# Renumbering of the weight ring's load positions, and a new spread of the retrieval and gate steps over the peer bodies

A Trainium2 kernel in raw Bass, reviewed for correctness before it was run.

## The reference

~~~python
import math, functools
import jax, jax.numpy as jnp
from jax import lax
import numpy as np
D_MODEL = 1024
BATCH = 1
SEQ = 1024
DEPTH = 1
DEC_BATCH = 8
DEC_SEQ = 4
PAST_LEN = 4096
PAGE_SIZE = 128
N_META = 16
POOL_WIDTH = D_MODEL // 2
POOL_WINDOWS = (2, 4, 8, 16)
POOL_GROUPS = len(POOL_WINDOWS)
POOL_GROUP_DIM = POOL_WIDTH // POOL_GROUPS
POOL_STATE = max(POOL_WINDOWS) - 1
HEAD_DIM = 64
N_HEADS = (D_MODEL // 2) // HEAD_DIM
N_KV_HEADS = 2
GROUP = N_HEADS // N_KV_HEADS
WINDOW = 128
ATTN_BLOCK = 128
ATTN_SCALE = HEAD_DIM ** -0.5
NUM_BUCKETS = 32
MAX_DISTANCE = 128
Q_DIM = N_HEADS * HEAD_DIM
KV_DIM = N_KV_HEADS * HEAD_DIM
OFF_Q = POOL_WIDTH
OFF_K = OFF_Q + Q_DIM
OFF_V = OFF_K + KV_DIM
OFF_GA = OFF_V + KV_DIM
OFF_GB = OFF_GA + D_MODEL
IN_DIM = OFF_GB + D_MODEL
PEER_HEADS = 8
N_KEYS = 128
N_EXPERTS = N_KEYS * N_KEYS
PEER_TOPK = 16
PEER_QDIM = 256
PEER_HALF = PEER_QDIM // 2
PEER_BLOCK = 128
ALPHA = (2 * DEPTH) ** 0.25
BETA = (8 * DEPTH) ** -0.25
LN_EPS = 1e-5
kernel_name = 'hybrid_pool_swa_peer_step'
def layer_norm(x, g, b):
    xf = x.astype(jnp.float32)
    mu = jnp.mean(xf, axis=-1, keepdims=True)
    var = jnp.mean(jnp.square(xf - mu), axis=-1, keepdims=True)
    return ((xf - mu) * lax.rsqrt(var + LN_EPS) * g + b).astype(x.dtype)
def rel_bucket(dist):
    n = jnp.maximum(dist, 0)
    max_exact = NUM_BUCKETS // 2
    large = max_exact + (jnp.log(jnp.maximum(n, max_exact).astype(jnp.float32) / max_exact)
                         / math.log(MAX_DISTANCE / max_exact)
                         * (NUM_BUCKETS - max_exact)).astype(jnp.int32)
    large = jnp.minimum(large, NUM_BUCKETS - 1)
    return jnp.where(n < max_exact, n, large)
def rel_bias(table, dist):
    b = table[rel_bucket(dist)].astype(jnp.float32)
    b = jnp.moveaxis(b, -1, 0)
    return b.reshape(N_KV_HEADS, GROUP, *dist.shape)
def sink_softmax(s, sink):
    sk = sink.astype(jnp.float32).reshape(N_KV_HEADS, GROUP, 1, 1)
    m = jnp.maximum(jnp.max(s, axis=-1, keepdims=True), sk)
    e = jnp.exp(s - m)
    return e / (jnp.sum(e, axis=-1, keepdims=True) + jnp.exp(sk - m))
def pool_mixer(p_new, p_prev, pos0, w_pool_mix, pool_scale):
    B, S, _ = p_new.shape
    ext = jnp.concatenate([p_prev, p_new], axis=1)
    cs = jnp.cumsum(ext.astype(jnp.float32), axis=1)
    cs = jnp.concatenate([jnp.zeros_like(cs[:, :1]), cs], axis=1)
    end = cs[:, POOL_STATE + 1:]
    pos = pos0 + jnp.arange(S)
    outs = []
    for g, w in enumerate(POOL_WINDOWS):
        sl = slice(g * POOL_GROUP_DIM, (g + 1) * POOL_GROUP_DIM)
        start = cs[:, POOL_STATE + 1 - w:POOL_STATE + 1 - w + S, sl]
        cnt = jnp.minimum(w, pos + 1).astype(jnp.float32)[None, :, None]
        outs.append((end[..., sl] - start) / cnt)
    pooled = jnp.stack(outs, axis=2) - p_new.reshape(B, S, POOL_GROUPS, POOL_GROUP_DIM).astype(jnp.float32)
    mixed = jnp.einsum('bsgc,gcd->bsgd', pooled.astype(p_new.dtype), w_pool_mix).reshape(B, S, POOL_WIDTH)
    return mixed * pool_scale, ext[:, -POOL_STATE:]
def swa_prompt(q, k, v, sink, rel_table):
    B, T = q.shape[:2]
    pad = (-T) % ATTN_BLOCK
    Tp = T + pad
    nb = Tp // ATTN_BLOCK
    padf = lambda a: jnp.pad(a, ((0, 0), (pad, 0), (0, 0), (0, 0)))
    qb = padf(q).reshape(B, nb, ATTN_BLOCK, N_KV_HEADS, GROUP, HEAD_DIM)
    kb = padf(k).reshape(B, nb, ATTN_BLOCK, N_KV_HEADS, HEAD_DIM)
    vb = padf(v).reshape(B, nb, ATTN_BLOCK, N_KV_HEADS, HEAD_DIM)
    shift = lambda a: jnp.concatenate([jnp.zeros_like(a[:, :1]), a[:, :-1]], axis=1)
    kk = jnp.concatenate([shift(kb), kb], axis=2)
    vv = jnp.concatenate([shift(vb), vb], axis=2)
    qi = jnp.arange(ATTN_BLOCK)[:, None]
    kj = jnp.arange(2 * ATTN_BLOCK)[None, :]
    dist = ATTN_BLOCK + qi - kj
    kpos = (jnp.arange(nb)[:, None] - 1) * ATTN_BLOCK + jnp.arange(2 * ATTN_BLOCK)[None, :] - pad
    mask = ((dist >= 0) & (dist < WINDOW))[None] & (kpos >= 0)[:, None, :]
    bias = rel_bias(rel_table, dist)
    s = jnp.einsum('bnqkgd,bnskd->bnkgqs', qb, kk).astype(jnp.float32) * ATTN_SCALE + bias
    s = jnp.where(mask[None, :, None, None], s, -jnp.inf)
    p = sink_softmax(s, sink)
    o = jnp.einsum('bnkgqs,bnskd->bnqkgd', p.astype(vv.dtype), vv).reshape(B, Tp, Q_DIM)[:, pad:]
    w = min(WINDOW, T)
    return o, k[:, -w:], v[:, -w:]
def swa_sample(q, k, v, ck, cv, sink, rel_table, pos0):
    B, S = q.shape[:2]
    W = ck.shape[1]
    kk = jnp.concatenate([ck, k], axis=1)
    vv = jnp.concatenate([cv, v], axis=1)
    qpos = pos0 + jnp.arange(S)
    kpos = jnp.concatenate([pos0 - W + jnp.arange(W), qpos])
    dist = qpos[:, None] - kpos[None, :]
    mask = (dist >= 0) & (dist < WINDOW)
    bias = rel_bias(rel_table, dist)
    qg = q.reshape(B, S, N_KV_HEADS, GROUP, HEAD_DIM)
    s = jnp.einsum('bqkgd,bskd->bkgqs', qg, kk).astype(jnp.float32) * ATTN_SCALE + bias
    s = jnp.where(mask, s, -jnp.inf)
    p = sink_softmax(s, sink)
    o = jnp.einsum('bkgqs,bskd->bqkgd', p.astype(vv.dtype), vv).reshape(B, S, Q_DIM)
    return o, kk[:, -W:], vv[:, -W:]
def peer(x, w_query, sub_keys, expert_u, expert_v):
    B, T, D = x.shape
    n = B * T
    pad = (-n) % PEER_BLOCK
    xt = jnp.pad(x.reshape(n, D), ((0, pad), (0, 0))).reshape(-1, PEER_BLOCK, D)
    def block(xb):
        q = (xb @ w_query).reshape(PEER_BLOCK, PEER_HEADS, 2, PEER_HALF)
        sc = jnp.einsum('thcd,hcnd->thcn', q, sub_keys).astype(jnp.float32)
        top_s, top_i = lax.top_k(sc, PEER_TOPK)
        cand = top_s[:, :, 0, :, None] + top_s[:, :, 1, None, :]
        cand_idx = top_i[:, :, 0, :, None] * N_KEYS + top_i[:, :, 1, None, :]
        best_s, best_j = lax.top_k(cand.reshape(PEER_BLOCK, PEER_HEADS, -1), PEER_TOPK)
        idx = jnp.take_along_axis(cand_idx.reshape(PEER_BLOCK, PEER_HEADS, -1), best_j, axis=-1)
        gate = jax.nn.softmax(best_s, axis=-1)
        u = jnp.take(expert_u, idx, axis=0)
        h = jax.nn.gelu(jnp.einsum('td,thkd->thk', xb, u).astype(jnp.float32), approximate=False)
        wgt = (gate * h).astype(xb.dtype)
        return jnp.einsum('thk,thkd->td', wgt, jnp.take(expert_v, idx, axis=0))
    y = lax.map(block, xt).reshape(-1, D)[:n]
    return y.reshape(B, T, D)
def layer_step(x, pool_prev, pos0, attn_fn, w_in, w_pool_mix, pool_scale, w_up_pool, w_up_attn,
               w_out, ln1_g, ln1_b, peer_w_query, peer_sub_keys, peer_u, peer_v, ln2_g, ln2_b):
    B, T, _ = x.shape
    z = x @ w_in
    p = z[..., :OFF_Q]
    q = z[..., OFF_Q:OFF_K].reshape(B, T, N_HEADS, HEAD_DIM)
    k = z[..., OFF_K:OFF_V].reshape(B, T, N_KV_HEADS, HEAD_DIM)
    v = z[..., OFF_V:OFF_GA].reshape(B, T, N_KV_HEADS, HEAD_DIM)
    g_pool = jax.nn.sigmoid(z[..., OFF_GA:OFF_GB])
    g_attn = jax.nn.sigmoid(z[..., OFF_GB:])
    pool_out, pool_state = pool_mixer(p, pool_prev, pos0, w_pool_mix, pool_scale)
    attn_out, k_state, v_state = attn_fn(q, k, v)
    m = g_pool * (pool_out @ w_up_pool) + g_attn * (attn_out @ w_up_attn)
    x = layer_norm(ALPHA * x + m @ w_out, ln1_g, ln1_b)
    x = layer_norm(ALPHA * x + peer(x, peer_w_query, peer_sub_keys, peer_u, peer_v), ln2_g, ln2_b)
    return x, k_state, v_state, pool_state
def setup_inputs(seed: int = 0) -> dict:
    key = jax.random.key(seed)
    ks = jax.random.split(key, 24)
    nrm = lambda k, shape, scale: jax.random.normal(k, shape, jnp.float32) * scale
    w_cache = min(WINDOW, PAST_LEN)
    return {
        'x_prompt': nrm(ks[0], (BATCH, SEQ, D_MODEL), 1.0),
        'x_sample': nrm(ks[1], (DEC_BATCH, DEC_SEQ, D_MODEL), 1.0),
        'cache_k': nrm(ks[2], (DEPTH, DEC_BATCH, w_cache, N_KV_HEADS, HEAD_DIM), 1.0),
        'cache_v': nrm(ks[3], (DEPTH, DEC_BATCH, w_cache, N_KV_HEADS, HEAD_DIM), 1.0),
        'state_pool': nrm(ks[4], (DEPTH, DEC_BATCH, POOL_STATE, POOL_WIDTH), 1.0),
        'meta_tokens': nrm(ks[5], (N_META, D_MODEL), 1.0),
        'rel_bias_table': nrm(ks[6], (NUM_BUCKETS, N_HEADS), 0.5),
        'w_in': nrm(ks[7], (DEPTH, D_MODEL, IN_DIM), D_MODEL ** -0.5),
        'w_pool_mix': nrm(ks[8], (DEPTH, POOL_GROUPS, POOL_GROUP_DIM, POOL_GROUP_DIM), POOL_GROUP_DIM ** -0.5),
        'pool_scale': 1.0 + nrm(ks[9], (DEPTH, POOL_WIDTH), 0.1),
        'attn_sinks': nrm(ks[10], (DEPTH, N_HEADS), 1.0),
        'w_up_pool': nrm(ks[11], (DEPTH, POOL_WIDTH, D_MODEL), POOL_WIDTH ** -0.5),
        'w_up_attn': nrm(ks[12], (DEPTH, Q_DIM, D_MODEL), Q_DIM ** -0.5),
        'w_out': nrm(ks[13], (DEPTH, D_MODEL, D_MODEL), BETA * D_MODEL ** -0.5),
        'ln1_g': 1.0 + nrm(ks[14], (DEPTH, D_MODEL), 0.02),
        'ln1_b': nrm(ks[15], (DEPTH, D_MODEL), 0.02),
        'peer_w_query': nrm(ks[16], (DEPTH, D_MODEL, PEER_HEADS * PEER_QDIM), D_MODEL ** -0.5),
        'peer_sub_keys': nrm(ks[17], (DEPTH, PEER_HEADS, 2, N_KEYS, PEER_HALF), PEER_HALF ** -0.5),
        'peer_u': nrm(ks[18], (DEPTH, N_EXPERTS, D_MODEL), D_MODEL ** -0.5),
        'peer_v': nrm(ks[19], (DEPTH, N_EXPERTS, D_MODEL), BETA),
        'ln2_g': 1.0 + nrm(ks[20], (DEPTH, D_MODEL), 0.02),
        'ln2_b': nrm(ks[21], (DEPTH, D_MODEL), 0.02),
    }
def reference(x_prompt, x_sample, cache_k, cache_v, state_pool, meta_tokens, rel_bias_table, w_in,
              w_pool_mix, pool_scale, attn_sinks, w_up_pool, w_up_attn, w_out, ln1_g, ln1_b,
              peer_w_query, peer_sub_keys, peer_u, peer_v, ln2_g, ln2_b):
    B = x_prompt.shape[0]
    meta = jnp.broadcast_to(meta_tokens.astype(x_prompt.dtype)[None], (B, N_META, D_MODEL))
    xp = jnp.concatenate([meta, x_prompt], axis=1)
    xs = x_sample
    kps, vps, sps, kss, vss, sss = [], [], [], [], [], []
    for l in range(DEPTH):
        lw = (w_in[l], w_pool_mix[l], pool_scale[l], w_up_pool[l], w_up_attn[l], w_out[l],
              ln1_g[l], ln1_b[l], peer_w_query[l], peer_sub_keys[l], peer_u[l], peer_v[l],
              ln2_g[l], ln2_b[l])
        attn_p = functools.partial(swa_prompt, sink=attn_sinks[l], rel_table=rel_bias_table)
        pool_zero = jnp.zeros((B, POOL_STATE, POOL_WIDTH), xp.dtype)
        xp, kp, vp, sp = layer_step(xp, pool_zero, 0, attn_p, *lw)
        attn_s = functools.partial(swa_sample, ck=cache_k[l], cv=cache_v[l], sink=attn_sinks[l],
                                   rel_table=rel_bias_table, pos0=PAST_LEN)
        xs, ksm, vsm, ssm = layer_step(xs, state_pool[l], PAST_LEN, attn_s, *lw)
        kps.append(kp); vps.append(vp); sps.append(sp)
        kss.append(ksm); vss.append(vsm); sss.append(ssm)
    return (xp[:, N_META:], xs, jnp.stack(kps), jnp.stack(vps), jnp.stack(sps),
            jnp.stack(kss), jnp.stack(vss), jnp.stack(sss))
_drawn_inputs = setup_inputs
def setup_inputs(seed=0):
    import zlib
    import numpy as np
    out = dict(_drawn_inputs(seed))
    spreads = {}
    factors = {'meta_tokens': 2.724, 'attn_sinks': 8.0, 'ln2_g': 2.948, 'ln2_b': 2.748}
    for name, (base, spread) in spreads.items():
        noise = np.random.default_rng([zlib.crc32(name.encode()), seed]).standard_normal(out[name].shape)
        drawn = base * np.exp(spread * noise) if base else spread * noise
        out[name] = __import__('jax').numpy.asarray(drawn.astype(out[name].dtype))
    for name, factor in factors.items():
        out[name] = (out[name] * factor).astype(out[name].dtype)
    return out
~~~

## The kernel before

This version passed the check below.

Parts that the change does not touch are left out, as marked.

~~~python
from contextlib import ExitStack
from functools import partial
import concourse.bass as bass
from concourse import mybir
F32 = mybir.dt.float32
I32 = mybir.dt.int32
U32 = mybir.dt.uint32
ALU = mybir.AluOpType
ACT = mybir.ActivationFunctionType
AX = mybir.AxisListType
P = 128
D = 1024
DC = D // P
GROUPS = 4
BLK = 2
GN = BLK * P
META = 16
SAMP = 32
SEQS = 8
DSEQ = 4
X0 = META + SAMP
COLS = X0 + GN
HD = 64
HPK = 4
WIN = 128
HIST = 16
PSTATE = 15
SCALE = HD ** -0.5
ALPHA = 2.0 ** 0.25
EPS = 1e-5
NEG = -1e30
HEADS = 8
TOPK = 16
SLOTS = HEADS * TOPK
RING = 8
BODY = 2 * RING
BATCH = 4
BODIES = SLOTS // BODY
PE_SLOTS = [k for k in range(BODY) if k % BATCH != BATCH - 1]
PE_TILES = RING - RING // BATCH
DVE_TILES = RING // BATCH
QUARTERS = P // SAMP
WR = 4
POS_K, POS_V, POS_IN, POS_UP, POS_OUT, POS_QRY, POS_END = 0, 1, 4, 28, 36, 44, 60
HOLES = (2, 3)
UNITS = POS_END - len(HOLES)
N_IN = POS_UP - POS_IN
N_UP = POS_OUT - POS_UP
N_OUT = POS_QRY - POS_OUT
N_QRY = POS_END - POS_QRY
FIRST_OVER_B = 2048 // (SAMP + GN)
PROJ = 2 + N_IN
def ordinal(pos):
    return pos if pos < HOLES[0] else pos - len(HOLES)
def loads_upto(pos):
    return sum(1 for n in range(pos % WR, pos + 1, WR) if n not in HOLES)
LOADS = [loads_upto(POS_END - WR + s) for s in range(WR)]
def wait(eng, sem, value):
    if not isinstance(value, int) or value > 0:
        eng.wait_ge(sem, value)
def hold(eng, sem, value):
    eng.wait_ge(sem, value)
    eng.nop(nofuse=True)
def nth(g, b):
    return b + 1 if isinstance(g, int) and g == 0 else g * BLK + (b + 2)
def first(g):
    return isinstance(g, int) and g == 0
def batches(half):
    n = BODY // BATCH // 2
    return range(2 * n) if half is None else range(half * n, half * n + n)
QUERY_STEPS = ((0, 1, -1, -2), (2, 3, -3, -4))
def layer_kernel(nc, xT, xT_extra, x_rows, xs_rows, w_a, w_q, uv, table, sinks, sink_rows, w_mix, pool_scale,
                 ln1_g, ln1_b, ln2_g, ln2_b, ckT, cv_rows, cache_v, stT,
                 ident_c, flip_c, onehot_c, linemask_c, sel_c, smask_c, iota_c, sel4_c,
                 line_scratch, score_scratch, y_prompt, y_sample, k_prompt, v_prompt, pool_prompt, k_sample, v_sample, pool_sample):
    with ExitStack() as ctx:
        def sb(name, shape, dt=F32):
            return ctx.enter_context(nc.sbuf_tensor(name, shape, dt))
        def sem(name):
            return ctx.enter_context(nc.semaphore(name))
# ... lines 81 to 89 left out
        ln2b = sb("ln2b", [P, D])
        wring = sb("wring", [P, WR, D + P])
        xm = sb("xm", [P, DC, COLS])
        poolT = sb("poolT", [P, 4, HIST + GN])
# ... lines 94 to 112 left out
        acc_v = sb("acc_v", [P, D])
        idxn = sb("idxn", [P, BLK, SLOTS], I32)
        idxc = sb("idxc", [P, BLK, SLOTS], I32)
        idx4 = sb("idx4", [P, SLOTS // QUARTERS], I32)
        gaten = sb("gaten", [P, BLK, SLOTS])
        gatec = sb("gatec", [P, BLK, SLOTS])
        gate4 = sb("gate4", [P, SLOTS // QUARTERS])
# ... lines 120 to 167 left out
        S = [att[:, 0:1024], att[:, 1024:2048]]
        PT = att[:, 2048:3072]
# ... lines 170 to 172 left out
        pj = [ctx.enter_context(nc.psum_tensor(f"pj{n}", [P, 512], F32)) for n in range(2)]
        acc = ctx.enter_context(nc.psum_tensor("acc", [P, D], F32))
        wide = [ctx.enter_context(nc.psum_tensor(f"wide{n}", [P, D], F32)) for n in range(2)]
# ... lines 176 to 180 left out
        bias_ps, bias_sb, sbias_ps, sbias_sb = sem("bias_ps"), sem("bias_sb"), sem("sbias_ps"), sem("sbias_sb")
        w_in_sem = [sem(f"w_tile{n}") for n in range(WR)]
        xt_in = sem("xt_in")
        xr_in = sem("xr_in")
        xs_in = sem("xs_in")
        ln1_in = sem("ln1_in")
        unit_done = sem("unit_done")
        proj_evac = sem("proj_evac")
        gate_sig = sem("gate_sig")
# ... lines 190 to 203 left out
        x4_in = sem("x4_in")
        carried = sem("carried")
        idx_ready = sem("idx_ready")
        gathered = [sem(f"gathered{n}") for n in range(RING)]
        slot_free = sem("slot_free")
        vslot_free = sem("vslot_free")
        accv_ready = sem("accv_ready")
        dot_done, gelu_done, w_ready, diag_done = sem("dot_done"), sem("gelu_done"), sem("w_ready"), sem("diag_done")
        acc_done, acc_read = sem("acc_done"), sem("acc_read")
        ln2_var, ln2_std, y_ready = sem("ln2_var"), sem("ln2_std"), sem("y_ready")
        y_out = [sem(f"y_out{n}") for n in range(BLK)]
        ys_out = sem("ys_out")
        states_out = sem("states_out")
        early_out = sem("early_out")
        N_CONSTS = 9
        EARLY_STORES = 14
        def lo(g, width):
            return 0 if first(g) else width
        block = ctx.enter_context(nc.Block())
        @block.sync
        def _(sp):
            for dst, src in ((ident[:, :], ident_c), (iota[:, :], iota_c),
                             (sink[:, :], sinks.partition_broadcast(P)), (wmix[:, :, :], w_mix),
                             (pscale[:, :], pool_scale), (ln2g[:, :], ln2_g.partition_broadcast(P)),
                             (ln2b[:, :], ln2_b.partition_broadcast(P)), (flip, flip_c), (sel4[:, :], sel4_c)):
                sp.dma_start(dst, src).then_inc(consts, 16)
            def load_unit(g, pos, it=0):
                before = pos - WR if pos - WR not in HOLES else pos - 2 * WR
                if before >= 0:
                    wait(sp, unit_done, g * UNITS + it * WR + (ordinal(before) + 1))
                elif not first(g):
                    wait(sp, unit_done, g * UNITS + (ordinal(before + POS_END) + 1 - UNITS))
                s = pos % WR
                if pos >= POS_QRY:
                    dst, src = wring[:, s, :], w_q[bass.ds(it * WR + (pos - POS_QRY), 1)]
                else:
                    dst, src = wring[:, s, 0:D], w_a[bass.ds(it * WR + ordinal(pos), 1)]
                sp.dma_start(dst, src.rearrange("o p f -> (o p) f")).then_inc(w_in_sem[s], 16)
            def load_loop(g, pos, n):
                with nc.sync.Fori(0, n // WR) as it:
                    for k in range(WR):
                        load_unit(g, pos + k, it)
            def load_first(g):
                wait(sp, unit_done, g * UNITS)
                if first(g):
                    sp.dma_start(xm[:, :, 0:X0], xT_extra).then_inc(xt_in, 16)
                    sp.dma_start(xm[:, :, X0:COLS], xT[0]).then_inc(xt_in, 16)
                else:
                    sp.dma_start(xm[:, :, X0:COLS],
                                 xT[bass.ds(g, 1)].rearrange("o p c n -> (o p) c n")).then_inc(xt_in, 16)
                for pos in (POS_K, POS_V, POS_IN + 2, POS_IN + 3):
                    load_unit(g, pos)
            def load_rest(g):
                load_unit(g, POS_IN)
                load_unit(g, POS_IN + 1)
                load_loop(g, POS_IN + WR, N_IN - WR)
                for b in range(BLK):
                    wait(sp, cur_ready[b], g)
                    sp.dma_start(x1n[:, b, :],
                                 x_rows[bass.ds(g * BLK + b, 1)].rearrange("o p d -> (o p) d")).then_inc(xr_in, 16)
                load_loop(g, POS_UP, N_UP)
                wait(sp, o_ready, g * 4 + 4)
                wait(sp, s_pt, 2)
                sp.dma_start(ln1g, ln1_g.partition_broadcast(P)).then_inc(ln1_in, 16)
                sp.dma_start(ln1b, ln1_b.partition_broadcast(P)).then_inc(ln1_in, 16)
                load_loop(g, POS_OUT, N_OUT)
                if not first(g):
                    store_block(g, 0)
                load_loop(g, POS_QRY, N_QRY)
            def store_block(g, b):
                wait(sp, y_ready, (g - 1) * BLK + (b + 1))
                dst = y_prompt[bass.ds((g - 1) * BLK + b, 1)].rearrange("o p d -> (o p) d")
                sp.dma_start(dst, x1c[:, b, :]).then_inc(y_out[b], 16)
            for dst, src in ((onehot[0:32], onehot_c), (lmask[0:HEADS], linemask_c), (tab[0:32], table),
                             (sel[0:DSEQ], sel_c)):
                sp.dma_start(dst, src).then_inc(bias_in, 16)
            sp.wait_ge(line_sb, 1)
            sp.dma_start(line_scratch, line[0:HEADS]).then_inc(line_st, 16)
            sp.wait_ge(line_st, 16)
            window = bass.AP(line_scratch.tensor, 0, [[1, P], [384, HEADS], [1, 2 * P]])
            sp.dma_start(att[:, 0:2048].rearrange("p (h j) -> p h j", h=HEADS), window).then_inc(line_ld, 16)
            for s in range(SEQS):
                sp.dma_start(kX[:, s, 0:WIN], ckT[:, s, :]).then_inc(early_in, 16)
# ... lines 287 to 299 left out
            for c in range(4):
                sp.dma_start(pool_sample[:, c], sPool[:, c, :, DSEQ:DSEQ + PSTATE]).then_inc(early_out, 16)
            sp.wait_ge(sc_evac, N_QRY)
            sp.dma_start(score_scratch, sScores).then_inc(early_out, 16)
            sp.wait_ge(x1_ready, BLK + 1)
# ... lines 305 to 322 left out
            for q in range(QUARTERS):
                rows = slice(SAMP * q, SAMP * (q + 1))
                sp.dma_start(idx4[rows, :], idxn[0:SAMP, 0, n * q:n * (q + 1)]).then_inc(samp_in, 16)
                sp.dma_start(gate4[rows, :], gaten[0:SAMP, 0, n * q:n * (q + 1)]).then_inc(samp_in, 16)
            for b in range(BLK):
                store_block(GROUPS, b)
# ... lines 329 to 364 left out
        def _(act):
# ... lines 366 to 370 left out
            def evac(g, n, src, dst, also=()):
                act.wait_ge(unit_done, g * UNITS + (n + 1))
                for s, d in also:
                    nc.scalar.activation(d, s, copy)
# ... lines 375 to 381 left out
            def gate_units(g, units):
                for c in units:
                    if c == FIRST_OVER_B and not first(g):
                        act.wait_ge(cur_ready[1], g)
                    evac(g, 10 + c, pj[c % 2][:, META if first(g) else X0:COLS], gates[:, c, lo(g, SAMP):])
            def attention_output(g, i):
                b, kv = divmod(i, 2)
                act.wait_ge(pt_ready, g * 4 + (i + 1))
                wait(act, o_ready, g * 4 + i)
                nc.scalar.activation(PT, wide[1][:, :], copy).then_inc(pt_evac, 1)
                act.wait_ge(o_ready, g * 4 + (i + 1))
# ... lines 393 to 463 left out
            def queries(g, it, half):
                for k in QUERY_STEPS[half]:
                    if k >= 0:
                        act.wait_ge(qry_ready, g * N_QRY + it * WR + (k + 1))
                        nc.scalar.activation(qyT[:, k % 2, lo(g, SAMP):],
                                             pj[k % 2][:, META if first(g) else X0:COLS], copy)\
                            .then_inc(qry_evac, 1)
                    else:
                        u = -k - 1
                        act.wait_ge(unit_done, g * UNITS + it * WR + (ordinal(POS_QRY) + u + 1))
                        ps = wide[u // 2][:, (u % 2) * 512:(u % 2) * 512 + 384]
                        if first(g):
                            nc.scalar.activation(sScores[:, bass.ds(it * (WR * P) + u * P, P)],
                                                 ps[0:SAMP, 256:384], copy)
                        nc.scalar.activation(big[:, bass.ds(it * (WR * P) + u * P, P)], ps[:, 0:P], copy)
                        nc.scalar.activation(big[:, bass.ds(it * (WR * P) + (2048 + u * P), P)], ps[:, P:2 * P],
                                             copy).then_inc(sc_evac, 1)
            def gate_exp(gate, count):
# ... lines 482 to 499 left out
            def rounds(g, body):
# ... lines 501 to 509 left out
                for i in range(4):
                    body(0, 2 + i, 0)
                    if i == 0 and not first(g):
                        gate_exp(gaten[:, 1, :], g * BLK)
                    exps(g, i)
                    gate_units(g, range(4 * i, 4 * i + 2))
# ... lines 516 to 526 left out
                body(0, 7, 1)
                if not first(g):
                    copy_sum((g - 1) * BLK, x1c[:, 0, :])
                body(1, 0, 0)
                if not first(g):
                    norm2((g - 1) * BLK)
                body(1, 0, 1)
# ... lines 534 to 539 left out
                x1_transposes(g)
                with nc.scalar.Fori(0, N_QRY // WR) as it:
                    for half in range(2):
                        body(1, it + 2, half)
                        queries(g, it, half)
                body(1, 6, 0)
                body(1, 6, 1)
                gate_exp(gaten[:, 0, :], g * BLK + 1)
                body(1, 7, 0)
                body(1, 7, 1)
                if not first(g):
                    copy_sum((g - 1) * BLK + 1, x1c[:, 1, :])
                    norm2((g - 1) * BLK + 1)
# ... lines 553 to 557 left out
            slots(n, 1)
            gate_exp(gaten[:, 1, :], GROUPS * BLK)
            slots(n, 2)
            with nc.scalar.Fori(3, BODIES - 1) as it:
                slots(n, it)
            gate_exp(gaten[0:SAMP, 0, :], GROUPS * BLK + 1)
            slots(n, BODIES - 1)
            copy_sum(n, x1c[:, 0, :])
# ... lines 566 to 576 left out
        def _(pe):
            mm = nc.tensor.matmul
            def unit_in(g, pos, it=None):
                s = pos % WR
                v = g * (16 * LOADS[s]) + 16 * loads_upto(pos)
                pe.wait_ge(w_in_sem[s], v if it is None else v + it * 16)
                return wring[:, s, 0:D].rearrange("p (c n) -> p c n", c=DC)
            def chunk(g, pos, ps, c0, need=None, it=None):
                w = unit_in(g, pos, it)
                for c in range(DC):
                    m = mm(ps[:, c0:COLS], w[:, c, :], xm[:, c, c0:COLS], start=(c == 0), stop=(c == DC - 1))
# ... lines 588 to 603 left out
            def attention_scores(g, i):
                b, kv = divmod(i, 2)
                rows = slice(HD * kv, HD * kv + HD)
                if i == 0:
                    pe.wait_ge(proj_evac, g * PROJ + 10)
                    wait(pe, sc_evac, g * N_QRY)
                else:
                    pe.wait_ge(o_evac, g * 4 + i)
# ... lines 612 to 632 left out
            def gate_units(g, units):
                for c in units:
                    pe.wait_ge(proj_evac, g * PROJ + (10 + c - 1))
                    chunk(g, POS_IN + 8 + c, pj[c % 2], META if first(g) else X0).then_inc(unit_done, 1)
            def sample_attention():
                pe.wait_ge(sq_ready, 1)
# ... lines 639 to 669 left out
            def units_k_v(g):
                pe.wait_ge(xt_in, 32 if first(g) else g * 16 + 32)
                wait(pe, qry_evac, g * N_QRY)
                chunk(g, POS_K, pj[0], lo(g, X0)).then_inc(unit_done, 1)
                w = unit_in(g, POS_V)
                parts = [(pj[1][:, b * P:(b + 1) * P], X0 + b * P, X0 + (b + 1) * P) for b in range(BLK)]
                if first(g):
                    parts += [(pj[1][0:SAMP, 256:384], META, X0), (pj[1][0:META, 384:512], 0, META)]
                for out, a, z in parts:
                    for c in range(DC):
                        m = mm(out, xm[:, c, a:z], w[:, c, :], start=(c == 0), stop=(c == DC - 1))
                m.then_inc(unit_done, 1)
            def units_pool(g, chunks):
                for n in chunks:
                    pe.wait_ge(proj_evac, g * PROJ + (n + 1))
                    chunk(g, POS_IN + n, pj[n % 2], lo(g, X0)).then_inc(unit_done, 1)
            def units_q(g, chunks):
                for n in range(4 + chunks[0], 4 + chunks[-1] + 1):
                    pe.wait_ge(proj_evac, g * PROJ + (n + 1))
                    chunk(g, POS_IN + n, pj[n % 2], META if first(g) else X0).then_inc(unit_done, 1)
            def mix(g):
                c0 = META if first(g) else X0
# ... lines 692 to 702 left out
            def ups(g, it, half):
                c0 = META if first(g) else X0
                for k in (2 * half, 2 * half + 1):
                    w = unit_in(g, POS_UP + k, it)
                    pe.wait_ge(up_read, g * N_UP + it * WR + (k + 1))
                    pa, pb = (pj[0], pj[1]) if k % 2 == 0 else (wide[1][:, 0:512], wide[1][:, 512:1024])
                    for ps, w0, src in ((pa, 0, pooled), (pb, 4, qT)):
                        for c in range(4):
                            m = mm(ps[:, c0:COLS], w[:, w0 + c, :], src[:, c, lo(g, SAMP):],
                                   start=(c == 0), stop=(c == 3))
                    m.then_inc(unit_done, 1)
            def outs(g, it):
                hold(pe, m_ready, g * N_UP + N_UP)
                for k in range(WR):
                    s = (POS_OUT + k) % WR
                    unit_in(g, POS_OUT + k, it)
                    w = wring[:, s, 0:D].rearrange("p (c n) -> p c n", c=4)
                    for b in range(BLK + first(g)):
                        full = wide[b] if b < BLK else acc
# ... lines 722 to 724 left out
                        for c in range(4):
                            m = mm(out, xm[:, (k % 2) * 4 + c, a:a + rows], w[:, c, :],
                                   start=(k % 2 == 0 and c == 0), stop=(k % 2 == 1 and c == 3))
                    m.then_inc(unit_done, 1)
            def x1_transposes(g):
                for b in range(BLK + first(g)):
                    pe.wait_ge(x1_ready, nth(g, b))
                    for c in range(DC):
                        if b < BLK:
                            m = mm(wide[b][:, c * P:(c + 1) * P], x1n[:, b, c * P:(c + 1) * P], ident[:, :],
                                   is_transpose=True, start=True, stop=True)
                        else:
                            m = mm(acc[:, c * SAMP:(c + 1) * SAMP], x1s[:, c * P:(c + 1) * P],
                                   ident[0:SAMP, 0:SAMP], is_transpose=True, start=True, stop=True)
                    m.then_inc(xt_ready, 1)
                hold(pe, xt_evac, nth(g, BLK - 1) + first(g))
            def queries(g, it, half):
                for k in QUERY_STEPS[half]:
                    if k >= 0:
                        if k >= 2:
                            pe.wait_ge(qry_evac, g * N_QRY + it * WR + (k - 1))
                        else:
                            wait(pe, qry_evac, g * N_QRY + it * WR)
                        chunk(g, POS_QRY + k, pj[k % 2], META if first(g) else X0, it=it).then_inc(qry_ready, 1)
                    else:
                        u = -k - 1
                        pe.wait_ge(qry_evac, g * N_QRY + it * WR + (u + 1))
                        wait(pe, sc_evac, g * N_QRY + it * WR)
                        keys = wring[:, u, D:D + P]
                        ps = wide[u // 2][:, (u % 2) * 512:(u % 2) * 512 + 384]
                        for b in range(BLK):
                            m = mm(ps[:, b * P:(b + 1) * P], qyT[:, u % 2, SAMP + b * P:SAMP + (b + 1) * P],
                                   keys, start=True, stop=True)
                        if first(g):
                            m = mm(ps[0:SAMP, 256:384], qyT[:, u % 2, 0:SAMP], keys, start=True, stop=True)
                        m.then_inc(unit_done, 1)
            def open_block(n, x, width=P):
                pe.wait_ge(acc_read, n + 1)
                for c in range(2):
                    mm(acc[0:width, c * 512:(c + 1) * 512], zeros[:, 0:width], x[:, c * 512:(c + 1) * 512],
                       start=True, stop=False)
            def slots(n, it, half=None, width=P):
                for r, k in enumerate(PE_SLOTS):
                    if k // BATCH not in batches(half):
                        continue
                    (pe.wait_ge if width == P else partial(hold, pe))(
                        diag_done, n * (BODIES * len(PE_SLOTS)) + it * len(PE_SLOTS) + (r + 1))
                    for c in range(2):
                        m = mm(acc[0:width, c * 512:(c + 1) * 512], diag[:, k % RING, 0:width],
                               ring[:, k % RING, D + c * 512:D + (c + 1) * 512], start=False, stop=False)
                    m.then_inc(slot_free, 1)
            def close_block(n, eye=ident, width=P):
                pe.wait_ge(accv_ready, n + 1)
                for c in range(2):
                    m = mm(acc[0:width, c * 512:(c + 1) * 512], eye[:, :], acc_v[:, c * 512:(c + 1) * 512],
                           start=False, stop=True)
                m.then_inc(acc_done, 1)
            def rounds(g, body):
                peer = not first(g)
                if peer:
                    pe.wait_ge(cur_ready[0], g)
# ... lines 786 to 826 left out
                x1_transposes(g)
                with nc.tensor.Fori(0, N_QRY // WR) as it:
                    for half in range(2):
                        body(1, it + 2, half)
# ... lines 831 to 858 left out
        def _(dve):
            V = nc.vector
# ... lines 861 to 961 left out
            def merge(g, chunks):
# ... lines 963 to 965 left out
                for j in chunks:
                    dve.wait_ge(unit_done, g * UNITS + (ordinal(POS_UP) + j + 1))
                    pa, pb = (pj[0], pj[1]) if j % 2 == 0 else (wide[1][:, 0:512], wide[1][:, 512:1024])
                    V.tensor_tensor(gates[:, j, l0:], gates[:, j, l0:], pa[:, c0:COLS], ALU.mult)
# ... lines 970 to 990 left out
            def norm1(g, blocks):
                dve.wait_ge(unit_done, g * UNITS + (ordinal(POS_OUT) + N_OUT))
                dve.wait_ge(ln1_in, g * 32 + 32)
                dve.wait_ge(xr_in, g * 32 + 32)
# ... lines 995 to 1002 left out
            def top16(top, idx, vals):
                sets = range(len(vals))
                for half in range(2):
# ... lines 1006 to 1012 left out
                    if half == 0:
                        for n in sets:
                            V.match_replace(vals[n], top[n][:, h8], vals[n], NEG)
                        fence()
            def retrieve_heads(sc, rows, heads):
                sets = [(h, c) for h in heads for c in range(2)]
                top16([tops[0:rows, h, c, :] for h, c in sets], [topi[0:rows, h, c, :] for h, c in sets],
                      [sc[:, (2 * h + c) * P:(2 * h + c + 1) * P] for h, c in sets])
                for h in heads:
                    V.tensor_tensor(sc[:, h * 256:(h + 1) * 256].rearrange("p (a c) -> p a c", a=TOPK),
                                    tops[0:rows, h, 0, :].unsqueeze(2).to_broadcast([rows, TOPK, TOPK]),
                                    tops[0:rows, h, 1, :].unsqueeze(1).to_broadcast([rows, TOPK, TOPK]), ALU.add)
                fence()
                top16([bests[0:rows, h, :] for h in heads], [bestj[0:rows, h, :] for h in heads],
                      [sc[:, h * 256:(h + 1) * 256] for h in heads])
            def retrieve_indices(sc, rows, idx, heads):
                hs = slice(heads[0], heads[-1] + 1)
                ks = slice(heads[0] * TOPK, (heads[-1] + 1) * TOPK)
                count = len(heads) * TOPK
                V.tensor_copy(topf[0:rows, hs], topi[0:rows, hs])
                own = sc[:, ks.start * TOPK:ks.stop * TOPK]
                hot = own.rearrange("p (m a) -> p m a", a=TOPK)
                hot4 = own.rearrange("p (h k a) -> p h k a", h=len(heads), k=TOPK)
                flat = bestj[0:rows, hs].rearrange("p h k -> p (h k)")
                for c in range(2):
# ... lines 1038 to 1047 left out
                    V.tensor_tensor(hot4, hot4, topf[0:rows, hs, c, :].unsqueeze(2)
                                    .to_broadcast([rows, len(heads), TOPK, TOPK]), ALU.mult)
                    fence()
                    V.tensor_reduce(ipart[0:rows, c, ks], hot, AX.X, ALU.add)
# ... lines 1052 to 1068 left out
            def hand_over(g, b, idle):
                wait(dve, y_out[b], idle)
                V.tensor_copy(idxc[:, b, :], idxn[:, b, :])
                V.tensor_copy(gatec[:, b, :], gaten[:, b, :])
                V.tensor_copy(x1c[:, b, :], x1n[:, b, :]).then_inc(cur_ready[b], 1)
            def open_block(n, x, share):
# ... lines 1075 to 1083 left out
                        V.tensor_tensor_reduce(u, u, x, 1.0, 0.0, ALU.mult, ALU.add, hdot[:, m % 2, j:j + 1])\
                            .then_inc(dot_done, 1)
                def weigh(m):
                    tile = (m * BATCH + BATCH - 1) % RING
                    dve.wait_ge(gelu_done, n * (SLOTS // BATCH) + it * (BODY // BATCH) + (m + 1))
                    V.tensor_tensor(hw[:, m % 2, :], hgelu[:, m % 2, :],
                                    gate[:, bass.ds(it * BODY + m * BATCH, BATCH)], ALU.mult).then_inc(w_ready, 1)
                    fence()
                    V.scalar_tensor_tensor(acc_v[:, :], ring[:, tile, D:2 * D], hw[:, m % 2, BATCH - 1:BATCH],
                                           acc_v[:, :], ALU.mult, ALU.add).then_inc(vslot_free, 1)
                for m in batches(half):
                    dots(m)
                    if opens and m == 0:
                        open_block(n, x, share)
                    weigh(m)
            def close_block():
                dve.drain().then_inc(accv_ready, 1)
            def norm2(n, x):
                dve.wait_ge(acc_read, n + 2)
                normalise(x, x, ln2g, ln2b, moments2, stats2, ln2_var, ln2_std, n + 1).then_inc(y_ready, 1)
            def retrieve_b(step, g):
                sc, idx = scores_of(1), idxn[:, 1, :]
                if step in (0, 1, 3):
                    heads = {0: range(2, 4), 1: range(4, 6), 3: range(6, 8)}[step]
                    retrieve_heads(sc, P, heads)
                if step == 3:
                    start_gates(P, gaten[:, 1, :])
                if step in (2, 3, 5):
                    heads = {2: range(0, 2), 3: range(2, 4), 5: range(4, 8)}[step]
                    retrieve_indices(sc, P, idx, heads)
                if step == 5:
                    end_gates(P, gaten[:, 1, :], g * BLK)
                    fence()
                    hand_over(g - 1, 1, g * 16)
            def rounds(g, body):
                peer = not first(g)
                sa, sb_ = scores_of(0), scores_of(1)
                for step in range(4):
                    body(0, step // 2, step % 2)
                    if peer:
                        retrieve_b(step, g)
                    if step == 2:
                        pool_windows(g)
                for i in range(4):
                    body(0, 2 + i, 0)
                    attention_pass(g, i)
                    body(0, 2 + i, 1)
                    if i == 0 and peer:
                        retrieve_b(5, g)
                if first(g):
                    sample_attention()
                body(0, 6, 0)
                body(0, 6, 1)
                merge(g, range(0, 2))
                body(0, 7, 0)
                merge(g, range(2, 4))
# ... lines 1140 to 1156 left out
                body(1, 2, 1)
                idx = idxn[:, 0, :]
                for step, heads in enumerate((range(0, 1), range(1, 2), range(2, 3), range(3, 4), range(4, 6),
                                              range(6, 7))):
                    body(1, 3 + step // 2, step % 2)
                    hold(dve, sc_evac, g * N_QRY + 2 * heads[-1] + 2)
                    retrieve_heads(sa, P, heads)
                    if step == 3:
                        retrieve_indices(sa, P, idx, range(0, 4))
                    if step == 5:
                        retrieve_indices(sa, P, idx, range(4, 6))
                body(1, 6, 0)
                hold(dve, sc_evac, g * N_QRY + N_QRY)
                retrieve_heads(sa, P, range(7, 8))
                start_gates(P, gaten[:, 0, :])
                body(1, 6, 1)
                retrieve_indices(sa, P, idx, range(6, 8))
                body(1, 7, 0)
                end_gates(P, gaten[:, 0, :], g * BLK + 1)
                fence()
                hand_over(g, 0, g * 16)
                retrieve_heads(sb_, P, range(0, 2))
                body(1, 7, 1)
                if peer:
                    close_block()
                    norm2((g - 1) * BLK + 1, x1c[:, 1, :])
            setup()
            dve.nop(nofuse=True).then_inc(up_read, 2)
            dve.nop(nofuse=True).then_inc(y_out[1], 16)
            dve.nop(nofuse=True).then_inc(vslot_free, DVE_TILES)
            rounds(0, lambda b, it, half: None)
            dve.drain().then_inc(acc_read, 1)
            with V.Fori(1, GROUPS) as g:
                rounds(g, lambda b, it, half: slots((g - 1) * BLK + b, it, x1c[:, b, :], gatec[:, b, :], half))
            n = (GROUPS - 1) * BLK
            x, gate = x1c[:, 0, :], gatec[:, 0, :]
            ss = scores_of(0)[0:SAMP]
            for step in range(2 * BODIES):
                slots(n, step // 2, x, gate, step % 2)
                if step < 6:
                    retrieve_b(step, GROUPS)
                elif step < 6 + HEADS:
                    if step == 6:
                        dve.wait_ge(samp_scores, 16)
                    retrieve_heads(ss, SAMP, range(step - 6, step - 5))
                    if step == 5 + HEADS:
                        start_gates(SAMP, gaten[0:SAMP, 0, :])
                        retrieve_indices(ss, SAMP, idxn[0:SAMP, 0, :], range(0, 4))
                elif step == 6 + HEADS:
                    retrieve_indices(ss, SAMP, idxn[0:SAMP, 0, :], range(4, HEADS))
                    end_gates(SAMP, gaten[0:SAMP, 0, :], GROUPS * BLK + 1).then_inc(samp_got, 1)
            close_block()
            xb, gate = x1c[:, 1, :], gatec[:, 1, :]
            slots(n + 1, 0, xb, gate)
            norm2(n, x)
            with V.Fori(1, BODIES) as it:
                slots(n + 1, it, xb, gate)
            close_block()
            dve.wait_ge(x4_in, 16 * (QUARTERS - 1))
            dve.wait_ge(samp_in, 16 * 2 * QUARTERS)
            slots(n + 2, 0, xs4[:, :], gate4[:, :], share=ALPHA / QUARTERS)
            norm2(n + 1, xb)
            slots(n + 2, 1, xs4[:, :], gate4[:, :])
            close_block()
            norm2(n + 2, x1s)
def kernel(**inputs):
    import numpy as np
    import concourse.bacc as bacc
    from concourse.bass_utils import run_bass_kernel_spmd
    a = {k: np.asarray(v) for k, v in inputs.items()}
    w_in = a["w_in"][0]
    def cols(w):
        return np.ascontiguousarray(w.reshape(DC, P, P).transpose(1, 0, 2)).reshape(P, D)
    wq = w_in[:, 512:1024].reshape(D, 2, HPK, HD).transpose(0, 2, 1, 3).reshape(D, 512)
    units = [cols(w_in[:, 1024:1152]), cols(w_in[:, 1152:1280])]
    units += [cols(w_in[:, n * P:(n + 1) * P]) for n in range(4)]
    units += [cols(wq[:, n * P:(n + 1) * P]) for n in range(4)]
# ... lines 1234 to 1241 left out
    wqry = a["peer_w_query"][0]
    keys = a["peer_sub_keys"][0].reshape(2 * HEADS, P, P)
    w_q = np.stack([np.concatenate([cols(wqry[:, n * P:(n + 1) * P]), keys[n].T], axis=1) for n in range(16)])
    x = a["x_prompt"][0]
    xT = x.reshape(GROUPS, GN, DC, P).transpose(0, 3, 2, 1)
# ... lines 1247 to 1270 left out
    arrays = {
# ... lines 1272 to 1283 left out
        "sel4": np.tile(np.eye(SAMP, dtype=np.float32), (QUARTERS, 1)),
# ... lines 1285 to 1290 left out
    args = [nc.dram_tensor(k, v.shape, mybir.dt.from_np(v.dtype), kind="ExternalInput").ap() for k, v in data.items()]
    args.append(nc.dram_tensor("line_scratch", (HEADS, 384), F32, kind="Internal").ap())
    args.append(nc.dram_tensor("score_scratch", (SAMP, 2048), F32, kind="Internal").ap())
    args += [nc.dram_tensor("out_" + k, s, F32, kind="ExternalOutput").ap() for k, s in outs.items()]
# ... lines 1295 to 1304 left out
~~~

## The change

The ring positions become consecutive: the first four loads of a group are now the first four units in consumption order, and the two unused positions move to the end of the group. Load waits, the first unrolled loads and the key slot are derived from the new positions. On the vector engine, block B's first four heads get their indices in one call. The sample rows' index work is spread over the late bodies two heads at a time, so that no single step carries a long stretch of retrieval.

~~~diff
--- before.py
+++ after.py
@@ -40,15 +40,15 @@
 PE_TILES = RING - RING // BATCH
 DVE_TILES = RING // BATCH
 QUARTERS = P // SAMP
 WR = 4
-POS_K, POS_V, POS_IN, POS_UP, POS_OUT, POS_QRY, POS_END = 0, 1, 4, 28, 36, 44, 60
-HOLES = (2, 3)
+POS_K, POS_V, POS_IN, POS_UP, POS_OUT, POS_QRY, POS_END = 0, 1, 2, 26, 34, 42, 60
+HOLES = (58, 59)
 UNITS = POS_END - len(HOLES)
 N_IN = POS_UP - POS_IN
 N_UP = POS_OUT - POS_UP
 N_OUT = POS_QRY - POS_OUT
-N_QRY = POS_END - POS_QRY
+N_QRY = HOLES[0] - POS_QRY
 FIRST_OVER_B = 2048 // (SAMP + GN)
 PROJ = 2 + N_IN
 def ordinal(pos):
     return pos if pos < HOLES[0] else pos - len(HOLES)
@@ -227,13 +227,14 @@
                              (pscale[:, :], pool_scale), (ln2g[:, :], ln2_g.partition_broadcast(P)),
                              (ln2b[:, :], ln2_b.partition_broadcast(P)), (flip, flip_c), (sel4[:, :], sel4_c)):
                 sp.dma_start(dst, src).then_inc(consts, 16)
             def load_unit(g, pos, it=0):
-                before = pos - WR if pos - WR not in HOLES else pos - 2 * WR
-                if before >= 0:
-                    wait(sp, unit_done, g * UNITS + it * WR + (ordinal(before) + 1))
-                elif not first(g):
-                    wait(sp, unit_done, g * UNITS + (ordinal(before + POS_END) + 1 - UNITS))
+                before, done = pos - WR, g * UNITS + it * WR
+                if before < 0:
+                    before, done = before + POS_END, done - UNITS
+                    before -= WR if before in HOLES else 0
+                if pos >= WR or not first(g):
+                    wait(sp, unit_done, done + (ordinal(before) + 1))
                 s = pos % WR
                 if pos >= POS_QRY:
                     dst, src = wring[:, s, :], w_q[bass.ds(it * WR + (pos - POS_QRY), 1)]
                 else:
@@ -250,14 +251,15 @@
                     sp.dma_start(xm[:, :, X0:COLS], xT[0]).then_inc(xt_in, 16)
                 else:
                     sp.dma_start(xm[:, :, X0:COLS],
                                  xT[bass.ds(g, 1)].rearrange("o p c n -> (o p) c n")).then_inc(xt_in, 16)
-                for pos in (POS_K, POS_V, POS_IN + 2, POS_IN + 3):
+                for pos in range(POS_K, WR):
                     load_unit(g, pos)
             def load_rest(g):
-                load_unit(g, POS_IN)
-                load_unit(g, POS_IN + 1)
-                load_loop(g, POS_IN + WR, N_IN - WR)
+                first_loop = WR + (POS_UP - WR) % WR
+                for pos in range(WR, first_loop):
+                    load_unit(g, pos)
+                load_loop(g, first_loop, POS_UP - first_loop)
                 for b in range(BLK):
                     wait(sp, cur_ready[b], g)
                     sp.dma_start(x1n[:, b, :],
                                  x_rows[bass.ds(g * BLK + b, 1)].rearrange("o p d -> (o p) d")).then_inc(xr_in, 16)
@@ -749,9 +751,9 @@
                     else:
                         u = -k - 1
                         pe.wait_ge(qry_evac, g * N_QRY + it * WR + (u + 1))
                         wait(pe, sc_evac, g * N_QRY + it * WR)
-                        keys = wring[:, u, D:D + P]
+                        keys = wring[:, (POS_QRY + u) % WR, D:D + P]
                         ps = wide[u // 2][:, (u % 2) * 512:(u % 2) * 512 + 384]
                         for b in range(BLK):
                             m = mm(ps[:, b * P:(b + 1) * P], qyT[:, u % 2, SAMP + b * P:SAMP + (b + 1) * P],
                                    keys, start=True, stop=True)
@@ -1107,10 +1109,10 @@
                     heads = {0: range(2, 4), 1: range(4, 6), 3: range(6, 8)}[step]
                     retrieve_heads(sc, P, heads)
                 if step == 3:
                     start_gates(P, gaten[:, 1, :])
-                if step in (2, 3, 5):
-                    heads = {2: range(0, 2), 3: range(2, 4), 5: range(4, 8)}[step]
+                if step in (2, 5):
+                    heads = {2: range(0, 4), 5: range(4, 8)}[step]
                     retrieve_indices(sc, P, idx, heads)
                 if step == 5:
                     end_gates(P, gaten[:, 1, :], g * BLK)
                     fence()
@@ -1198,13 +1200,14 @@
                 elif step < 6 + HEADS:
                     if step == 6:
                         dve.wait_ge(samp_scores, 16)
                     retrieve_heads(ss, SAMP, range(step - 6, step - 5))
-                    if step == 5 + HEADS:
-                        start_gates(SAMP, gaten[0:SAMP, 0, :])
-                        retrieve_indices(ss, SAMP, idxn[0:SAMP, 0, :], range(0, 4))
+                    if step in (8, 10, 12):
+                        retrieve_indices(ss, SAMP, idxn[0:SAMP, 0, :], range(step - 8, step - 6))
                 elif step == 6 + HEADS:
-                    retrieve_indices(ss, SAMP, idxn[0:SAMP, 0, :], range(4, HEADS))
+                    start_gates(SAMP, gaten[0:SAMP, 0, :])
+                    retrieve_indices(ss, SAMP, idxn[0:SAMP, 0, :], range(6, 8))
+                else:
                     end_gates(SAMP, gaten[0:SAMP, 0, :], GROUPS * BLK + 1).then_inc(samp_got, 1)
             close_block()
             xb, gate = x1c[:, 1, :], gatec[:, 1, :]
             slots(n + 1, 0, xb, gate)
~~~

## The check

The check is the build for the chip, then a run in the instruction-level simulator with its race detector on. The run must end, and the outputs must be finite and agree with the reference within bounds. The ways it can end:

A. it passes
B. a data race: two accesses to the same memory (SBUF, PSUM or DRAM) that nothing orders, a PSUM bank conflict among them
C. a semaphore race: a wait that different increments can meet, or an increment or clear that is not ordered with a wait and can change what the wait sees
D. deadlock or hang: instructions wait on each other for ever, whether the build finds the cycle, the simulator stops, or the run times out
E. NaN or inf turns up in an output or on the way
F. wrong values: finite, but they differ from the reference by more than the check allows
G. a read of memory that was never written or still holds another tile's data, or an access out of bounds
H. the build refuses the kernel: no space, an operand or instruction that the hardware rules do not allow, or a check of the builder such as low-precision accumulation
I. the chip stops the program with an error

## The review, before the run

**Ring positions.** With `HOLES = (58, 59)`, `ordinal(pos)` equals `pos` for every real unit. K is 0, V is 1, IN is 2..25, UP 26..33, OUT 34..41 and QRY 42..57. These are the ordinals the old numbering gave, so `w_a` indexing and every `unit_done` wait on ACT and DVE keep their values. `UNITS` stays 58 and `N_QRY` 16.

**Load counts.** `LOADS` becomes 15, 15, 14, 14, which sums to 58. `load_rest` computes `first_loop = 4 + 22 % 4 = 6`, loads 4 and 5 singly, then 20 units in five trips. UP, OUT and QRY are whole multiples of four. `unit_in` adds 16 per trip, which matches one load per slot per trip.

**Slot reuse.** For positions 0..3 of a later group, `before` is 56, 57, 54, 55, the last users of those slots. The waits are (g-1)*58 plus 57, 58, 55, 56, all implied by `wait(sp, unit_done, g * UNITS)` in `load_first`. For `pos >= 4`, the wait is on `pos - 4` plus `it * WR`. Each `w_in_sem[s]` therefore has one DMA in flight. Safe.

**Key slot.** `POS_QRY % 4` is 2, and `(POS_QRY + u) % WR` follows it. `outs` and `chunk` already take the slot from the position. Safe.

**Block B retrieval.** Step 2 now indexes heads 0..3. Heads 0 and 1 were retrieved at the end of the previous round, and 2 and 3 at step 0. `own` covers only those heads' score columns. `start_gates` followed directly by a body already occurs for block A. Safe.

**Sample indices.** Steps 8, 10 and 12 index heads 0-1, 2-3 and 4-5, each already retrieved. Step 14 takes 6-7, and the `else` is step 15 only, since `2 * BODIES` is 16. The data order on DVE is right.

**Sample gates against ACT.** This is the place that deserves the least trust. `start_gates` moved from step 13 to step 14, while the ACT stream is untouched:

- ACT runs bodies 3..6 in `Fori(3, BODIES - 1)`, then `gate_exp(gaten[0:SAMP, 0, :], GROUPS * BLK + 1)`, then `slots(n, BODIES - 1)`.
- `gate_exp` takes the exponential of what `start_gates` leaves in `gaten`. Its body is left out, but its count of 9 fits the ninth `start_gates`: four for block A, four for block B and one for the samples. After `retrieve_b(3, GROUPS)` only eight have run.
- Each DVE step begins with `slots(n, step // 2, x, gate, step % 2)`. Step 14 therefore runs body 7, half 0, before it reaches `start_gates`.
- In that half, `weigh(0)` waits for `gelu_done` at `n * (SLOTS // BATCH) + it * (BODY // BATCH) + (m + 1)`. With n = 6, it = 7, m = 0 this is 192 + 28 + 1 = 221.
- ACT's bodies up to 6 bring `gelu_done` to 220. The 221st GELU needs the dot products of body 7 and belongs to ACT's `slots(n, 7)`, which is queued behind `gate_exp`.

ACT waits for a gate signal that DVE issues after body 7's first half. DVE waits inside that half for a GELU that ACT issues after the gate exponential. Both streams are in order, so neither can move.

In the old version `start_gates` followed body 6, half 1, so ACT was released before body 7. The other two gate handoffs keep that order: block A starts its gates before `body(1, 6, 1)` while ACT exponentiates after it, and block B starts after body 1 while ACT exponentiates before body 2.

The only escape would be a left-out ACT `slots` that computes the next body's GELU early. Body 7's dot products do not exist before DVE enters body 7, so that is implausible. The earlier groups should run cleanly, so the stop comes in the tail.

Chances: A 6%, B 2%, C 1%, D 86%, E 1%, F 2%, G 1%, H 1%, I 0%.

Forecast: D

## The result

The version deadlocked.

~~~text
DeadlockException: Deadlock detected!
simulate(): machine quiescent with 17 timeline(s) still parked — deadlock:
  core 0 I-10012: parked on DeviceAcquire { device: Engine { engine: Activation, component: WAIT_STAGE }, role: OTHER, parts: DeviceParts { mask: 65535, mode: 0 } }
  core 0 I-1281: parked on SemWait { wait: SyncWait { sync_type: semaphore, id: 172, ant_name: Some("slot_free"), wait_mode: sem_ge_reg, wait_value: None, wait_reg: Some("Pool_tmp_1278") }, receive_overhead_ns: 8 }
  core 0 I-3445: parked on SemWait { wait: SyncWait { sync_type: semaphore, id: 154, ant_name: Some("gmax_ready"), wait_mode: sem_ge_imm, wait_value: Some(9), wait_reg: None }, receive_overhead_ns: 8 }
  core 0 I-3447: parked on DeviceAcquire { device: Engine { engine: Activation, component: WAIT_STAGE }, role: OTHER, parts: DeviceParts { mask: 65535, mode: 0 } }
  core 0 I-3449: parked on DeviceAcquire { device: Engine { engine: Activation, component: WAIT_STAGE }, role: OTHER, parts: DeviceParts { mask: 65535, mode: 0 } }
  core 0 I-6020: parked on DeviceAcquire { device: Engine { engine: PE, component: WAIT_STAGE }, role: OTHER, parts: DeviceParts { mask: 65535, mode: 0 } }
  core 0 I-6020: parked on SemWait { wait: SyncWait { sync_type: semaphore, id: 178, ant_name: Some("diag_done"), wait_mode: sem_ge_reg, wait_value: None, wait_reg: Some("PE_tmp_6017") }, receive_overhead_ns: 29 }
  core 0 I-6021: parked on DeviceAcquire { device: Engine { engine: PE, component: WAIT_STAGE }, role: OTHER, parts: DeviceParts { mask: 65535, mode: 0 } }
  core 0 I-6023: parked on DeviceAcquire { device: Engine { engine: PE, component: WAIT_STAGE }, role: OTHER, parts: DeviceParts { mask: 65535, mode: 0 } }
  core 0 I-825: parked on SemWait { wait: SyncWait { sync_type: semaphore, id: 159, ant_name: Some("samp_got"), wait_mode: sem_ge_imm, wait_value: Some(1), wait_reg: None }, receive_overhead_ns: 0 }
  core 0 I-9435: parked on SemWait { wait: SyncWait { sync_type: semaphore, id: 176, ant_name: Some("gelu_done"), wait_mode: sem_ge_imm, wait_value: Some(221), wait_reg: None }, receive_overhead_ns: 7 }
  core 0 I-9436: parked on DeviceAcquire { device: Engine { engine: DVE, component: WAIT_STAGE }, role: OTHER, parts: DeviceParts { mask: 65535, mode: 0 } }
  Core 0: DVE waits for ACT, ACT waits for DVE.
  The program has branches, so an instruction said to be still to come may never run.
[cut]
~~~

## The repair

A later version passed the same check. Against the failing version:

~~~diff
--- before.py
+++ after.py
@@ -1197,20 +1197,21 @@
                 slots(n, step // 2, x, gate, step % 2)
                 if step < 6:
                     retrieve_b(step, GROUPS)
                 elif step < 6 + HEADS:
                     if step == 6:
                         dve.wait_ge(samp_scores, 16)
                     retrieve_heads(ss, SAMP, range(step - 6, step - 5))
                     if step in (8, 10, 12):
                         retrieve_indices(ss, SAMP, idxn[0:SAMP, 0, :], range(step - 8, step - 6))
+                    if step == 5 + HEADS:
+                        start_gates(SAMP, gaten[0:SAMP, 0, :])
                 elif step == 6 + HEADS:
-                    start_gates(SAMP, gaten[0:SAMP, 0, :])
                     retrieve_indices(ss, SAMP, idxn[0:SAMP, 0, :], range(6, 8))
                 else:
                     end_gates(SAMP, gaten[0:SAMP, 0, :], GROUPS * BLK + 1).then_inc(samp_got, 1)
             close_block()
             xb, gate = x1c[:, 1, :], gatec[:, 1, :]
             slots(n + 1, 0, xb, gate)
             norm2(n, x)
             with V.Fori(1, BODIES) as it:
                 slots(n + 1, it, xb, gate)
~~~

## Why

**The fault.** The change moves `start_gates(SAMP, gaten[0:SAMP, 0, :])` from step 13 (`step == 5 + HEADS`) to step 14 (`step == 6 + HEADS`). The ACT stream that depends on it stays as it was.

**Code order on ACT, in the tail:**

1. `with nc.scalar.Fori(3, BODIES - 1) as it: slots(n, it)`, which is bodies 3 to 6.
2. `gate_exp(gaten[0:SAMP, 0, :], GROUPS * BLK + 1)`, with count 9.
3. `slots(n, BODIES - 1)`, which is body 7.

**Code order on DVE in the failing version, at step 14:**

1. `slots(n, step // 2, x, gate, step % 2)`, which is body 7, half 0. Its `weigh(0)` waits on `gelu_done`.
2. `start_gates(SAMP, ...)`.

**Who waits for whom.** DVE stands at its item 1. The value wanted is `n * (SLOTS // BATCH) + it * (BODY // BATCH) + (m + 1)`. With n = 6, it = 7 and m = 0 that is 192 + 28 + 1 = 221. No other n, body and batch gives 221, because a body has four batches and a block eight bodies.

ACT's bodies up to 6 bring the count to 220. The 221st increment belongs to ACT's item 3, and ACT stands at item 2. There it waits for the ninth gate maximum, which DVE gives only at its own item 2.

**The tool's message.** I-9435 is parked on `gelu_done` at 221. I-3445 is parked on `gmax_ready` at 9, the count passed to `gate_exp`. The tool adds "DVE waits for ACT, ACT waits for DVE."

The wait on `samp_got` follows from this: its increment comes after `end_gates` at step 15. PE's wait on `diag_done` and the Pool's on `slot_free` fit peer slots that have stopped, though the code that makes the diagonals is left out.

**The repair.** It puts `if step == 5 + HEADS: start_gates(...)` back after the last `retrieve_heads` and removes the call from step 14. At step 13 the largest value DVE needs first is 192 + 24 + 4 = 220, which ACT supplies before its `gate_exp`. DVE then starts the gates, ACT passes to body 7, and DVE finds 221 at step 14. This removes the cycle itself and hides nothing from the checker.

**Lines that had nothing to do with it.** The repair keeps the ring renumbering, the new `load_unit`, the key slot and block B's merged index step. It also keeps the sample indices at steps 8, 10, 12 and 14, and `end_gates` at step 15. All of these passed in the later version.

**Not settled.** The bodies of `start_gates`, `gate_exp` and ACT's `slots` are left out. That `start_gates` raises `gmax_ready` is inferred from the matching count and from the repair. Moving ACT's `gate_exp` into body 7 instead was not run.

## On a chip

The same order would hang a chip. Engines run their own streams and meet only at semaphores, and the Trainium skill's page "Debugging Trainium Hangs" lists an unsatisfiable set of semaphore waits as a cause of kernel hangs. This rests on that page, on the skill's page "Trainium Architecture — The Big Picture" for the separate streams, and on the code; no chip run is shown.

## The review in hindsight

The review was right. The deciding step was to set the moved `start_gates` against the unchanged ACT order and give the wait a number: "With n = 6, it = 7, m = 0 this is 192 + 28 + 1 = 221." The tool printed that value. It also counted the ninth `start_gates`, which matches `gmax_ready` at 9.

It has one small inaccuracy. It says of block B that ACT "exponentiates before body 2". That holds in the tail, where `gate_exp(gaten[:, 1, :], GROUPS * BLK)` precedes `slots(n, 2)`. In `rounds`, ACT calls `body(0, 2 + i, 0)` first and `gate_exp` after it. The conclusion stands, because in both places DVE starts those gates at step 3, before body 2.

## What to carry to other kernels

When a step that signals another engine moves later in one in-order stream, write down what that stream must now wait for before it signals. Then check that the other engine supplies it before its own wait on the signal. In software-pipelined code, compute the awaited count at the new place and compare it with the count the partner has reached when it stops. A move that keeps every data dependency on its own engine can still close a cycle across two.
